# A change to a kernel

A Trainium2 kernel in raw Bass. Each change is traced through the code before it is run; then its result is given, and at the end why.

## The inputs

From the reference program:

~~~python
D_MODEL = 1024
BATCH = 1
SEQ = 256
DEPTH = 2
D_MIX = D_MODEL
POOL_WIDTH = D_MIX // 4
POOL_WINDOWS = (2, 4, 8, 16)
POOL_GROUP_DIM = POOL_WIDTH // len(POOL_WINDOWS)
NSA_WIDTH = D_MIX - POOL_WIDTH
N_Q_HEADS = 8
HEAD_DIM = NSA_WIDTH // N_Q_HEADS
N_KV_GROUPS = 2
HEADS_PER_GROUP = N_Q_HEADS // N_KV_GROUPS
KV_WIDTH = N_KV_GROUPS * HEAD_DIM
N_BRANCHES = 3
CMP_STRIDE = 16
CMP_BLOCK = 2 * CMP_STRIDE
SLC_BLOCK = 64
N_SELECT = 16
WINDOW = 512
Q_BLOCK = 128
D_FF = 2816
D_IN = POOL_WIDTH + NSA_WIDTH + 6 * KV_WIDTH + N_BRANCHES * N_Q_HEADS
ALPHA = (2.0 * DEPTH) ** 0.25
BETA = (8.0 * DEPTH) ** -0.25
LN_EPS = 1e-5
NEG_BIG = -1e30
SEL_BIG = 1e30
GRID_W = 64
CTX_LEN = 256
HEAD_DIM_2 = 64
A_Q_HEADS = 8
A_KV_HEADS = 2
B_HEADS = 4
B_KEY_DIM = 128
B_VAL_DIM = 128
HGRN_CHUNK = 32
C_HEADS = 16
NA_ROWS = 8
NA_COLS = 16
CONV_W = 3
ROPE_THETA = 10000.0
EPS = 1e-6
ATTN_SCALE = HEAD_DIM_2 ** -0.5
HGRN_SCALE = B_KEY_DIM ** -0.5
N_EVEN = (DEPTH + 1) // 2
def setup_inputs(seed=0):
    out = dict(first_inputs(seed))
    for name, value in second_inputs(seed + 1).items():
        if name != "x":
            out[name + "_2"] = value
    return out
def setup_inputs(seed=0):
    import zlib
    import numpy as np
    out = dict(_drawn_inputs(seed))
    spreads = {}
    factors = {'pool_scale': 8.0,
     'cmp_pos_k': 57.01,
     'cmp_pos_v': 8.0,
     'even_q_norm_2': 6.966,
     'even_k_norm_2': 8.0,
     'odd_rpb_2': 8.0,
     'ffn_conv_b_2': 4.206}
    for name, (base, spread) in spreads.items():
        noise = np.random.default_rng([zlib.crc32(name.encode()), seed]).standard_normal(out[name].shape)
        drawn = base * np.exp(spread * noise) if base else spread * noise
        out[name] = jnp.asarray(drawn.astype(out[name].dtype))
    for name, factor in factors.items():
        out[name] = (out[name] * factor).astype(out[name].dtype)
    return out
~~~

## The kernel

This version passes the check below. Parts that the changes do not touch are left out, as marked.

~~~python
from contextlib import ExitStack, contextmanager
import numpy as np
import concourse.bass as bass
from concourse import mybir
class Buffers:
    pass
class Unit:
    def __init__(self, q, key, n, bias, v, out):
        self.q, self.key, self.n, self.bias, self.v, self.out = q, key, n, bias, v, out
class Conv:
    def __init__(self, tap, bias):
        self.tap, self.bias = tap, bias
# ... lines 13 to 16 left out
AX = mybir.AxisListType
ds = bass.ds
P = 128
D = 1024
FT = D // P
S = 256
# ... lines 23 to 27 left out
BANK = 512
# ... lines 29 to 38 left out
KVW = NG * HD
STRIDE = 16
CBLK = 32
NC = S // STRIDE - 1
# ... lines 43 to 45 left out
HD2 = 64
GQ, GKV = 8, 2
BH = 4
HGRN_SCALE = 128 ** -0.5
BQ0 = GQ * HD2 + 2 * GKV * HD2
# ... lines 51 to 57 stand in the diff
NAC = 16
DY = 15
DX = 31
CONV = 3
CT = 2 * NF
# ... lines 63 to 73 left out
def shape_constants():
    c = {}
    eye = np.eye(P, dtype=np.float32)
    c["c_ident"] = eye
    c["c_alpha"] = (np.float32(ALPHA) * eye).astype(np.float32)
    i = np.arange(P)
    c["c_causal"] = np.where(i[None, :] <= i[:, None], 0.0, NEG).astype(np.float32)
    t = np.arange(S)
    ends = np.arange(NC) * STRIDE + CBLK - 1
    cm = np.where(ends[None, :] <= t[:, None], 0.0, NEG).astype(np.float32)
    c["c_cmp"] = cm.reshape(TT, P, NC).transpose(1, 0, 2).copy()
    c["c_any"] = (t >= ends[0]).astype(np.float32).reshape(TT, P).T.copy()
    band = np.zeros((S, len(POOL_WINDOWS), S), np.float32)
    for g, w in enumerate(POOL_WINDOWS):
        for tt in range(S):
            band[max(tt + 1 - w, 0):tt + 1, g, tt] = 1.0 / min(tt + 1, w)
        band[t, g, t] -= 1.0
    c["c_band"] = band.reshape(TT, P, len(POOL_WINDOWS), S).transpose(1, 0, 2, 3).copy()
    nf = HD2 // 4
    inv = 10000.0 ** (-np.arange(nf, dtype=np.float32) / np.float32(nf))
    ang = np.concatenate([(t // GW)[:, None] * inv, (t % GW)[:, None] * inv], axis=1).astype(np.float32)
    for name, f in (("c_cos", np.cos), ("c_sin", np.sin)):
# ... lines 96 to 115 stand in the diff
        for k in range(GW):
            x = k - q + NAC - 1 if start[q] <= k < start[q] + NAC else DX
            for r in range(2):
                pick[r, x, k, r, q] = 1.0
    c["c_pick"] = pick.reshape(2 * 32, GW, P).copy()
# ... lines 121 to 154 left out
def load_ahead(sp, s, ahead):
    for dst, src in ahead:
        sp.dma_start(dst, src).then_inc(s["ahead_in"], 16)
    if ahead:
        sp.wait_ge(s["ahead_in"], 16 * len(ahead))
# ... lines 160 to 228 left out
def ln_vector(dve, k, s, t, par_g, par_b):
    for tt in range(TT):
# ... lines 231 to 238 left out
        dve.scalar_tensor_tensor(t.shift[:, tt:tt + 1], t.mv[:, tt, 0:1], -1.0, t.rstd[:, tt:tt + 1], ALU.mult, ALU.mult).then_inc(s["ln_shift"], 1)
        dve.tensor_scalar(t.z[:, tt, 0:BANK], k.ps[:, 2 * tt, :], t.mv[:, tt, 0:1], t.rstd[:, tt:tt + 1], ALU.subtract,
                          ALU.mult).then_inc(s["z0_ready"], 1)
# ... lines 242 to 245 left out
    for tt in range(TT):
# ... lines 247 to 254 left out
def turned(k, f, bank=4):
    return k.ps[:, bank + f // 2, f % 2 * S:(f % 2 + 1) * S]
def turn_tensor(pe, k, s, z, sem, st=0, bank=4):
    for tt in range(TT):
# ... lines 259 to 265 left out
    def sb(name, shape):
        return ctx.enter_context(nc.sbuf_tensor(f"{name}_{nc.next_id()}", shape, F32))
# ... lines 268 to 276 left out
def post_scalar(act, k, s, t, st=0):
    if st == 0:
        act.activation(t.shift[:, 0:1], k.eps[:, 1:2], ACT.Sqrt)
    for tt in range(TT):
        made, at = st * TT + tt + 1, 4 * st + 2 * tt
# ... lines 282 to 287 left out
        act.activation(t.z[:, tt, BANK:D], k.ps[:, at + 1, :], ACT.Copy, scale=t.rstd[:, tt:tt + 1]).then_inc(s["z1_ready"], 1)
def post_scale(dve, k, s, t, st=0):
    for tt in range(TT):
        made, at = st * TT + tt + 1, 4 * st + 2 * tt
# ... lines 292 to 294 left out
        dve.tensor_scalar(t.z[:, tt, 0:BANK], k.ps[:, at, :], t.rstd[:, tt:tt + 1], None, ALU.mult).then_inc(s["z0_ready"], 1)
# ... lines 296 to 313 left out
def ffn_phase(nc, k, w_gate, w_up, w_down, src, ln=None, conv=None, post=None, mod=None, loaded=None, ahead=(), reloads=False):
# ... lines 315 to 319 left out
    with ExitStack() as ctx:
        def sb(name, shape, dt=F32):
            return ctx.enter_context(nc.sbuf_tensor(f"{name}_{nc.next_id()}", shape, dt))
# ... lines 323 to 338 left out
        with phase(nc, names) as (block, s):
# ... lines 340 to 379 left out
            def _(pe):
# ... lines 381 to 388 left out
                def first_gate_up():
                    for p, (wt, x) in enumerate(((gu_hi, x_hi), (gu_lo, x_hi), (gu_hi, x_lo))):
                        for a in range(2):
                            if p == 0:
                                pe.wait_ge(s["w_hi"], a + 1)
# ... lines 394 to 566 left out
def out_phase(nc, k, chunks, ln=None, post=None, ahead=(), stream=None, raw=None):
    names = ["w0_in", "w1_in", "w2_in", "hi_made", "lo_made", "chunk_done", "ahead_in"] + (LN_SEMS if ln else POST_SEMS)
    LAST = len(chunks) - 1
    SLOTS = 3
    with ExitStack() as ctx:
        def sb(name, shape):
            return ctx.enter_context(nc.sbuf_tensor(f"{name}_{nc.next_id()}", shape, F32R))
        w_hi, w_lo = sb("out_w_hi", [P, SLOTS, D]), sb("out_w_lo", [P, SLOTS, D])
# ... lines 575 to 640 left out
def mixer1_project(nc, k, m, w, l):
# ... lines 642 to 644 left out
    with ExitStack() as ctx:
        def sb(name, shape, dt=F32):
            return ctx.enter_context(nc.sbuf_tensor(f"{name}_{nc.next_id()}", shape, dt))
        w_q = sb("w_in_q", [P, FT, NH * HD])
        x_hi, x_lo = sb("mix_x_hi", [P, FT, S], F32R), sb("mix_x_lo", [P, FT, S], F32R)
        w_hi, w_lo = sb("mix_w_hi", [P, 2, FT, KVW], F32R), sb("mix_w_lo", [P, 2, FT, KVW], F32R)
# ... lines 651 to 661 left out
        with phase(nc, names) as (block, s):
# ... lines 663 to 683 left out
            def _(pe):
# ... lines 685 to 740 left out
                for g in range(NG):
                    last = pe.matmul(k.ps[0:NC, 7, g * HD:(g + 1) * HD], hidden[:, 1, g, :], w2[:, 1, :], start=True, stop=True,
                                     skip_group_check=True)
# ... lines 744 to 782 left out
            def _(dve):
# ... lines 784 to 801 left out
                for n in range(2):
                    lo(2 + n)
                    dve.wait_ge(s["feat_done"], n + 1)
                    for g in range(NG):
                        toks = k.ps[0:HD, 4 + n, g * S:(g + 1) * S].rearrange("d (b c) -> d c b", c=STRIDE)
                        for half in range(2):
                            c0 = half * STRIDE
# ... lines 809 to 816 left out
def mixer1_attend(nc, k, m, w, l):
    names = ["q_staged", "c_done", "c_max", "c_exp", "c_step", "c_ready", "ct_done", "ct_ready",
             "s_done", "max_ready", "e_ready", "rs_step", "p_ready", "t_done", "t_ready", "pv_done", "o_used", "out_w"]
    SET = [(g, tt) for g in range(NG) for tt in range(TT)]
    NS = len(SET)
    UNITS = SET * 2
    NU = len(UNITS)
    with ExitStack() as ctx:
        def sb(name, shape):
            return ctx.enter_context(nc.sbuf_tensor(f"{name}_{nc.next_id()}", shape, F32))
# ... lines 827 to 835 left out
        with phase(nc, names) as (block, s):
# ... lines 837 to 857 left out
            def _(pe):
                with pe.Fori(0, HPG // 2) as j:
                    def compressed(h):
# ... lines 861 to 863 left out
                        for u, (g, tt) in enumerate(SET):
                            pe.matmul(c_bank[:, u, :], q_st[:, h, g, tt * P:(tt + 1) * P], m.kc_T[:, g, :], start=True, stop=False,
                                      skip_group_check=True)
# ... lines 867 to 875 left out
                    def scores(u):
# ... lines 877 to 880 left out
                        for b, key in enumerate((m.ks_T, m.kw_T)):
                            pe.matmul(s_bank(u)[:, b, 0:n], q_st[:, u // NS, g, tt * P:(tt + 1) * P], key[:, g, 0:n], start=True, stop=False,
                                      skip_group_check=True)
                            last = pe.matmul(s_bank(u)[:, b, n - P:n], k.ident[:, :], k.causal[:, :], start=False, stop=True,
                                             skip_group_check=True)
# ... lines 886 to 995 left out
        def sb(name, shape):
            return ctx.enter_context(nc.sbuf_tensor(f"{name}_{nc.next_id()}", shape, F32))
# ... lines 998 to 1016 left out
        for at, name, plus in ((1, "pre_mix", 1.0), (2, "post_mix", 0.0), (4, "pre_ffn", 1.0), (5, "post_ffn", 0.0)):
# ... lines 1018 to 1025 left out
class Bias:
    PER = 5
# ... lines 1028 to 1041 left out
    def products(self, pe, k, s, banks):
        pe.wait_ge(s["rpb_ready"], 1)
        m = BIAS_ROWS * CH
        for n in banks:
            if n >= 4:
                pe.wait_ge(s["bias_used"], n - 3)
            for c in range(n * self.PER, min((n + 1) * self.PER, GW)):
                at = c % self.PER * m
# ... lines 1050 to 1060 left out
def prenorm_phase(nc, k, b, l, ffn, streams, ahead=(), first=False, bias=None):
    names = ["sq_done", "side_step", "acc_step", "acc_done", "sum_done", "std_done", "r_done", "diag_done", "spread", "scaled", "n_done", "ahead_in"]
    names += Bias.SEMS if bias else []
    c0, n = streams[0] * S, len(streams) * S
    NT = n // P
    BY_ACT = (2, 3, 0, 1, 5, 4)
    with ExitStack() as ctx:
        def sb(name, shape):
            return ctx.enter_context(nc.sbuf_tensor(f"{name}_{nc.next_id()}", shape, F32))
# ... lines 1070 to 1072 left out
        with phase(nc, names) as (block, s):
# ... lines 1074 to 1076 left out
            def affine(f, st):
                at = (3 if ffn else 0) * FT + f
# ... lines 1079 to 1113 left out
            def _(pe):
# ... lines 1115 to 1118 left out
                for tt in range(NT):
                    last = pe.matmul(k.ps[:, 0, tt:tt + 1], sq[:, 6, tt * P:(tt + 1) * P], k.eps[:, 2:3], start=True, stop=True,
                                     skip_group_check=True)
# ... lines 1122 to 1163 left out
    def sb(name, shape):
        return ctx.enter_context(nc.sbuf_tensor(f"{name}_{nc.next_id()}", shape, F32))
# ... lines 1166 to 1169 left out
    m.w_in = sb("gqa_w", [P, FT, BQ0])
# ... lines 1171 to 1178 left out
def gqa_project(nc, k, b, m, hgrn):
# ... lines 1180 to 1182 left out
    with ExitStack() as ctx:
        def sb(name, shape):
            return ctx.enter_context(nc.sbuf_tensor(f"{name}_{nc.next_id()}", shape, F32))
# ... lines 1186 to 1188 left out
        kd = sb("k_twice", [P, 2 * TT, GKV, 2, HD2])
# ... lines 1190 to 1253 left out
def soft_tensor(pe, k, s, a, units, base, extra, first_value):
    def scores(u):
        if u >= 3:
            pe.wait_ge(s["e_ready"], base + (u - 2))
        pe.matmul(k.ps[:, a.banks[u % 3], 0:units[u].n], units[u].q, units[u].key, start=True, stop=True).then_inc(s["s_done"], 1)
    def turn(u):
        pe.wait_ge(s["p_ready"], base + (u + 1))
# ... lines 1261 to 1265 left out
    def values(u):
# ... lines 1267 to 1269 left out
        for c, v in enumerate(units[u].v):
            last = pe.matmul(units[u].out, v, a.pt[:, u % 2, c, :], start=(c == 0), stop=(c == len(units[u].v) - 1),
                             skip_group_check=True)
        last.then_inc(s["pv_done"], 1)
# ... lines 1274 to 1282 left out
def soft_vector(dve, k, s, a, units, base, side=lambda u: None):
    nu = len(units)
    for u in range(nu + 1):
        if u < nu:
# ... lines 1287 to 1292 left out
            dve.reduce_max(a.nmax[:, u % 3:u % 3 + 1], k.ps[:, bank, 0:n], AX.X, negate=True).then_inc(s["max_ready"], 1)
        if u >= 1:
# ... lines 1295 to 1299 left out
            dve.tensor_scalar(e, e, a.rs[:, v % 3:v % 3 + 1], None, ALU.mult).then_inc(s["p_ready"], 1)
            side(v)
def soft_scalar(act, k, s, a, units, base, side=lambda u: None):
    nu = len(units)
    for u in range(nu + 2):
# ... lines 1305 to 1311 left out
        if u >= 2:
# ... lines 1313 to 1315 left out
            if v >= 2:
                act.wait_ge(s["pv_done"], base + (v - 1))
# ... lines 1318 to 1321 left out
    def sb(name, shape):
        return ctx.enter_context(nc.sbuf_tensor(f"{name}_{nc.next_id()}", shape, F32))
# ... lines 1324 to 1331 left out
def gqa_attend(nc, k, b, m, ahead):
    names = ["q_staged", "q_turned", "q_ready", "o_used", "ahead_in"] + SOFT_SEMS
    NP = GQ // GKV // 2
    with ExitStack() as ctx:
        def sb(name, shape):
            return ctx.enter_context(nc.sbuf_tensor(f"{name}_{nc.next_id()}", shape, F32))
# ... lines 1338 to 1340 left out
        with phase(nc, names) as (block, s):
# ... lines 1342 to 1362 left out
            def _(pe):
                with pe.Fori(0, NP) as j:
# ... lines 1365 to 1369 left out
                    def queries(u):
                        if u % (nu // GKV) == 0:
                            pe.wait_ge(s["q_ready"], j * 2 + (u // (nu // GKV) + 1))
# ... lines 1373 to 1380 left out
            def _(act):
                act.sem_inc(s["o_used"], 2)
                with act.Fori(0, NP) as j:
                    for g in range(GKV):
                        act.wait_ge(s["q_turned"], j * 2 + (g + 1))
                        act.activation(q_T[:, g, :], k.ps[:, 6 + g, :], ACT.Copy, scale=HD2 ** -0.5).then_inc(s["q_ready"], 1)
                    soft_scalar(act, k, s, a, units, j * nu)
                    for g in range(GKV):
                        act.wait_ge(s["pv_done"], j * nu + (g + 1) * (nu // GKV))
# ... lines 1390 to 1392 left out
def odd_attend(nc, k, b, w, wq, spare, ahead):
# ... lines 1394 to 1397 left out
    with ExitStack() as ctx:
        def sb(name, shape, dt=F32):
            return ctx.enter_context(nc.sbuf_tensor(f"{name}_{nc.next_id()}", shape, dt))
        h_hi, h_lo = sb("odd_h_hi", [P, FT, S + CTX], F32R), sb("odd_h_lo", [P, FT, S + CTX], F32R)
        w_hi, w_lo = (sb(f"odd_w_{x}", [P, 3, FT, 2, P], F32R) for x in ("hi", "lo"))
# ... lines 1403 to 1407 left out
        with phase(nc, names) as (block, s):
            w_in = [s["w0_in"], s["w1_in"]]
# ... lines 1410 to 1429 left out
            def _(sp):
                for n in range(2):
                    sp.sem_inc(w_in[n], 48)
                with sp.Fori(0, TURNS - 1) as j:
                    for n in range(2):
                        sp.wait_ge(s["w_lo"], j * 6 + (5 + n))
                        for part in range(3):
                            sp.dma_start(wq[n][:, part, :, :], cols[j * 2 + (n + 2), part]).then_inc(w_in[n], 16)
# ... lines 1438 to 1440 left out
            def _(pe):
                def body(j, more):
                    hl = ((w_hi, h_hi), (w_hi, h_lo), (w_lo, h_hi))
                    for i, (n, part) in enumerate(PARTS[:4]):
# ... lines 1445 to 1454 left out
                        last.then_inc(s["proj_done"], 1)
                    def values():
                        pe.wait_ge(s["w_lo"], j * 6 + 6)
                        for tt in range(2 * TT):
# ... lines 1459 to 1463 left out
                            if tt % 2:
                                last.then_inc(s["proj_done"], 1)
# ... lines 1466 to 1478 left out
            def _(dve):
                def split(i, turn):
                    n, part = PARTS[i]
                    dve.wait_ge(s["w_hi"], turn * 6 + (i + 1))
# ... lines 1483 to 1494 left out
            def _(act):
                def split(i, turn):
                    n, part = PARTS[i]
                    act.wait_ge(w_in[n], turn * 48 + 48)
                    act.activation(w_hi[:, part, :, n, :], wq[n][:, part, :, :], ACT.Copy).then_inc(s["w_hi"], 1)
                def body(j, more):
                    for n in range(2):
                        act.wait_ge(s["proj_done"], j * 6 + (2 * n + 1))
                        act.activation(q_T[:, n, :], k.ps[:, 6, 0:S], ACT.Copy, scale=HD2 ** -0.5).then_inc(s["proj_used"], 1)
                        act.wait_ge(s["proj_done"], j * 6 + (2 * n + 2))
                        act.activation(k_T[:, n, :], k.ps[:, 7, :], ACT.Copy).then_inc(s["proj_used"], 1)
                    for half in range(2):
                        act.wait_ge(s["proj_done"], j * 6 + (5 + half))
# ... lines 1508 to 1510 left out
                    act.wait_ge(s["pv_done"], j * nu + nu)
# ... lines 1512 to 1519 left out
def hgrn_buffers(nc, ctx, w):
    def sb(name, shape):
        return ctx.enter_context(nc.sbuf_tensor(f"{name}_{nc.next_id()}", shape, F32))
    m = Buffers()
# ... lines 1524 to 1530 stand in the diff
def hgrn_loads(m, w, i):
# ... lines 1532 to 1538 stand in the diff
    NU = 2 * TILES
    UNITS = [(d, tt) for d in range(2) for tt in range(TILES)]
    N9 = NLV + 2
    N8 = NLV + 1
    with ExitStack() as ctx:
        def sb(name, shape, dt=F32):
            return ctx.enter_context(nc.sbuf_tensor(f"{name}_{nc.next_id()}", shape, dt))
        wh, lvl, gain = m.wh, m.lvl, m.gain
        e = m.e[:, :, :].rearrange("p u (n t) -> p u n t", t=P)
        h_hi, h_lo = m.h_hi, m.h_lo
        w_hi, w_lo = sb("hgrn_w_hi", [P, FT, 2, P], F32R), sb("hgrn_w_lo", [P, FT, 2, P], F32R)
# ... lines 1550 to 1552 left out
        kk = sb("hgrn_k", [P, 2, TILES, P])
        ab = sb("hgrn_abs", [P, 2, TILES * P])
        g = ab[:, :, :].rearrange("p d (t n) -> p d t n", n=P)
        v = sb("hgrn_v", [P, TILES, P])
        sg = sb("hgrn_gate", [P, TILES, P])
        kd = sb("hgrn_kd", [P, 2, NLV, P])
# ... lines 1559 to 1579 stand in the diff
            def cross(d):
                l0, l1 = order(d, 0)
                c0, c1 = order(d, 1)
                key = lambda tt: ke[:, d * TILES + tt, :]
                qry = lambda tt: qs[:, d * TILES + tt, :]
                return [(c0, c1, key(c0), qry(c1)), (l0, l1, key(l0), qry(l1)),
                        (c0, l0, kx[:, d, :], qry(l0)), (c0, l1, kx[:, d, :], qx[:, d, :]),
                        (c1, l0, key(c1), qry(l0)), (c1, l1, key(c1), qx[:, d, :])]
            @block.sync
            def _(sp):
                with sp.Fori(0, BH - 1) as i:
                    sp.wait_ge(s["w_lo01"], i * 2 + 2)
                    sp.wait_ge(s["w_lo234"], i * 3 + 3)
                    for dst, src in hgrn_loads(m, w, i + 1):
                        sp.dma_start(dst, src).then_inc(s["w_in"], 16)
# ... lines 1595 to 1600 left out
            def _(pe):
                SPLITS = ((w_hi, h_hi), (w_hi, h_lo), (w_lo, h_hi))
                def part(h, n):
                    if n < 2:
                        pe.wait_ge(s["w_lo01"], h * 2 + (n + 1))
                    else:
                        pe.wait_ge(s["w_lo234"], h * 3 + 1)
                    for f in range(FT):
                        for p, (wt, x) in enumerate(SPLITS):
                            last = pe.matmul(k.ps[:, n, :], wt[:, f, n % 2, :], x[:, f, :], start=(f == 0 and p == 0), stop=(f == FT - 1 and p == 2))
                    last.then_inc(s["proj_done"], 1)
                def values_and_gates(h):
                    pe.wait_ge(s["w_lo234"], h * 3 + 3)
                    for tt in range(TILES):
                        for f in range(FT):
                            for p, (wt, x) in enumerate(SPLITS):
                                last = pe.matmul(k.ps[:, 3 + tt // 2, tt % 2 * 2 * P:(tt % 2 + 1) * 2 * P], x[:, f, tt * P:(tt + 1) * P],
                                                 wt[:, f, :, :].rearrange("p a n -> p (a n)"), start=(f == 0 and p == 0),
                                                 stop=(f == FT - 1 and p == 2), skip_group_check=True)
                        if tt % 2:
                            last.then_inc(s["proj_done"], 1)
                def decays_to_token_major(h):
                    for d in range(2):
                        pe.wait_ge(s["g_ready"], h * 2 + (d + 1))
                        for tt in range(TILES):
                            last = pe.transpose(k.ps[:, 5 + d, tt * P:(tt + 1) * P], g[:, d, tt, :], k.ident[:, :])
                        last.then_inc(s["g_turned"], 1)
                def tiles(i, more):
                    pe.matmul(k.ps[:, O, :], k.zero[:, :], k.x_T[:, 0, :], start=True, stop=False, skip_group_check=True)
                    pe.wait_ge(s["g_lo"], i * 2 + 2)
                    pe.wait_ge(s["q_ready"], i + 1)
                    pe.wait_ge(s["abs_ready"], i * 2 + 2)
                    def sums(u):
                        d, tt = UNITS[u]
                        if u >= 1:
                            pe.wait_ge(s["e_ready"], i * NU + u)
                        for c in range(3):
                            for p, part in enumerate((g_hi, g_lo)):
                                last = pe.matmul(CUM_PS[:, c, :], part[:, d, tt, :], cum[:, d, c, :], start=(p == 0), stop=(p == 1))
                        last.then_inc(s["cum_done"], 1)
                    def scores(u):
                        d, tt = UNITS[u]
                        pe.wait_ge(s["qk_q"], i * NU + (u + 1))
# ... lines 1644 to 1660 stand in the diff
                            sums(u)
                        if 1 <= u <= NU:
                            scores(u - 1)
                        if u == NU and more:
                            pe.wait_ge(s["e_ready"], i * NU + NU)
# ... lines 1666 to 1668 left out
                def cross_scores(i, d):
# ... lines 1670 to 1672 left out
                    for n, (_, _, key, qry) in enumerate(cross(d)):
                        last = pe.matmul(X_PS[:, n * P:(n + 1) * P], key, qry, start=True, stop=True, skip_group_check=True)
                    last.then_inc(s["x_done"], 1)
                def cross_values(i):
                    for d in range(2):
                        pe.wait_ge(s["x_used"], i * 2 + (d + 1))
                        for n, (src, dst, _, _) in enumerate(cross(d)):
                            last = pe.matmul(k.ps[:, O, dst * P:(dst + 1) * P], px[:, d, n, :], v[:, src, :], start=False,
                                             stop=(d == 1), skip_group_check=True)
                    last.then_inc(s["o_done"], 1)
                def turn_out(i):
                    pe.wait_ge(s["y_ready"], i + 1)
                    for tt in range(TILES):
                        last = pe.transpose(k.ps[:, O, tt * P:(tt + 1) * P], y[:, tt, :], k.ident[:, :])
                    last.then_inc(s["y_turned"], 1)
                def body(i, more):
                    tiles(i, more)
                    cross_scores(i, 0)
                    if more:
                        part(i + 1, 1)
                    cross_scores(i, 1)
                    if more:
                        part(i + 1, 2)
# ... lines 1696 to 1701 stand in the diff
                        decays_to_token_major(i + 1)
                    pe.wait_ge(s["y_used"], i + 1)
                for n in range(3):
                    part(0, n)
                values_and_gates(0)
                pe.wait_ge(s["cum_ready"], 1)
# ... lines 1708 to 1710 left out
            def _(act):
                def split(h, part):
                    if part >= 2:
                        act.wait_ge(s["proj_done"], h * 5 + (part - 1))
                    act.activation(w_hi[:, :, part % 2, :], wh[:, :, part, :], ACT.Copy).then_inc(s["w_hi"], 1)
                def queries(h):
                    act.wait_ge(s["proj_done"], h * 5 + 1)
                    act.activation(q[:, :, :].rearrange("p t d -> p (t d)"), k.ps[:, 0, :], ACT.Silu).then_inc(s["q_ready"], 1)
                def keys(h, d):
                    act.wait_ge(s["proj_done"], h * 5 + (2 + d))
                    act.activation(kk[:, d, :, :].rearrange("p t d -> p (t d)"), k.ps[:, 1 + d, :], ACT.Sigmoid, scale=-1.0)
                    act.activation(ab[:, d, :], k.ps[:, 1 + d, :], ACT.Abs).then_inc(s["abs_ready"], 1)
                def softplus(h):
                    act.wait_ge(s["abs_ready"], h * 2 + 2)
                    for d in range(2):
                        act.activation(ab[:, d, :], ab[:, d, :], ACT.Exp, scale=-1.0).then_inc(s["soft_step"], 1)
                    act.wait_ge(s["soft_step"], h * 4 + 2)
                    for d in range(2):
                        act.activation(ab[:, d, :], ab[:, d, :], ACT.Ln, bias=k.eps[:, 2:3]).then_inc(s["soft_step"], 1)
                def values_and_gates(h):
                    for n in range(2):
                        act.wait_ge(s["proj_done"], h * 5 + (4 + n))
                        both = k.ps[:, 3 + n, :].rearrange("p (t a d) -> p t a d", t=2, a=2)
                        act.activation(sg[:, 2 * n:2 * n + 2, :], both[:, :, 0, :], ACT.Silu)
                        act.activation(v[:, 2 * n:2 * n + 2, :], both[:, :, 1, :], ACT.Copy).then_inc(s["v_ready"], 1)
                def decays(h):
                    for d in range(2):
# ... lines 1738 to 1753 stand in the diff
                def norm(i):
                    act.wait_ge(s["o_done"], i + 1)
                    for tt in range(TILES):
                        last = act.activation(y[:, tt, :], k.ps[:, O, tt * P:(tt + 1) * P], ACT.Square, accum_out=ss[:, tt:tt + 1])
# ... lines 1758 to 1760 left out
                def body(i, more):
# ... lines 1762 to 1779 left out
                    act.activation(b.y_T[:, ds(i + BH, 1), :].rearrange("p a t -> p (a t)"), k.ps[:, O, :], ACT.Copy).then_inc(s["y_used"], 1)
                    if more:
                        decays(i + 1)
                for part in range(2):
                    split(0, part)
# ... lines 1785 to 1790 stand in the diff
                    split(0, 3 + d)
                    keys(0, d)
                softplus(0)
                values_and_gates(0)
# ... lines 1795 to 1797 left out
            def _(pool):
                def split(h):
                    for part in range(2):
                        pool.wait_ge(s["w_hi"], h * SPLIT + (part + 1))
                        pool.tensor_tensor(w_lo[:, :, part, :], wh[:, :, part, :], w_hi[:, :, part, :].bitcast(F32), ALU.subtract).then_inc(s["w_lo01"], 1)
                def body(i, more):
                    pool.wait_ge(s["abs_ready"], i * 2 + 2)
                    pool.wait_ge(s["q_scaled"], i + 1)
                    for u in range(NU):
                        d, tt = UNITS[u]
                        pool.wait_ge(s["e_ready"], i * NU + (u + 1))
                        if u >= 2:
# ... lines 1810 to 1817 stand in the diff
                heads(pool, body)
            @block.vector
            def _(dve):
                def split(h, part):
                    dve.wait_ge(s["w_hi"], h * SPLIT + (part + 1))
                    dve.tensor_tensor(w_lo[:, :, part % 2, :], wh[:, :, part, :], w_hi[:, :, part % 2, :].bitcast(F32), ALU.subtract).then_inc(s["w_lo234"], 1)
# ... lines 1824 to 1828 left out
                def queries(h):
                    dve.wait_ge(s["q_ready"], h + 1)
                    q_all = q[:, :, :].rearrange("p t d -> p (t d)")
                    dve.tensor_scalar(q_all, q_all, HGRN_SCALE, None, ALU.mult).then_inc(s["q_scaled"], 1)
                def decays(h):
                    for d in range(2):
                        dve.wait_ge(s["soft_step"], h * 4 + (3 + d))
                        dve.scalar_tensor_tensor(g[:, d, :, :].rearrange("p t d -> p (t d)"), k.ps[:, 1 + d, :], 0.0, ab[:, d, :], ALU.min,
                                                 ALU.subtract).then_inc(s["g_ready"], 1)
                def gates(h):
                    dve.wait_ge(s["v_ready"], h * 2 + 2)
                    dve.tensor_tensor(sg[:, :, :], sg[:, :, :], gain[:, :].unsqueeze(1).broadcast_to([P, TILES, P]), ALU.mult).then_inc(s["gate_ready"], 1)
                def tiles(i):
                    dve.wait_ge(s["q_scaled"], i + 1)
                    def probs(u):
# ... lines 1844 to 1854 stand in the diff
                            dve.wait_ge(s["e_ready"], i * NU + (u + 1))
                            end = P - 1 if d == 0 else 0
# ... lines 1857 to 1867 stand in the diff
                        dve.tensor_scalar(kx[:, d, :], ke[:, d * TILES + c0, :], tot[:, d * TILES + c1:d * TILES + c1 + 1], None, ALU.mult)
                        dve.tensor_scalar(qx[:, d, :], qs[:, d * TILES + l1, :], tot[:, d * TILES + l0:d * TILES + l0 + 1], None,
                                          ALU.mult).then_inc(s["x_ready"], 1)
                def norm(i):
# ... lines 1872 to 1874 left out
                    dve.wait_ge(s["gate_ready"], i + 1)
                    for tt in range(TILES):
                        last = dve.scalar_tensor_tensor(y[:, tt, :], k.ps[:, O, tt * P:(tt + 1) * P], r[:, tt:tt + 1], sg[:, tt, :],
                                                        ALU.mult, ALU.mult)
                    last.then_inc(s["y_ready"], 1)
                def body(i, more):
# ... lines 1881 to 1884 left out
                        for part in range(2, SPLIT):
                            split(i + 1, part)
                    norm(i)
                    if more:
# ... lines 1889 to 1894 stand in the diff
                decays(0)
                gates(0)
                decays_lo(0)
                heads(dve, body)
OUT_SLOTS = 4
def out_both_phase(nc, k, b, l, stream, raw):
    names = ["w0_in", "w1_in", "w2_in", "w3_in", "hi_made", "lo_made"] + POST_SEMS
    SLOTS = OUT_SLOTS
    BEHIND = 3
    with ExitStack() as ctx:
        def sb(name, shape, dt=F32R):
            return ctx.enter_context(nc.sbuf_tensor(f"{name}_{nc.next_id()}", shape, dt))
        w_hi, w_lo = sb("both_w_hi", [P, FT, D]), sb("both_w_lo", [P, FT, D])
# ... lines 1908 to 1911 left out
        with phase(nc, names) as (block, s):
# ... lines 1913 to 1920 left out
            def _(pe):
                for st in range(2):
                    for n in range(FT):
# ... lines 1924 to 1929 left out
                        for tt in range(TT):
                            at = st * S + tt * P
# ... lines 1932 to 1939 left out
            def _(act):
                for n in range(FT):
                    act.activation(y_hi[:, n, :], b.y_T[:, n, :], ACT.Copy)
                    act.wait_ge(s[f"w{n % SLOTS}_in"], n // SLOTS * 16 + 16)
                    act.activation(w_hi[:, n, :], raw[:, n % SLOTS, :], ACT.Copy).then_inc(s["hi_made"], 1)
# ... lines 1945 to 1947 left out
            def _(dve):
                for n in range(FT):
                    dve.wait_ge(s["hi_made"], n + 1)
                    dve.tensor_tensor(y_lo[:, n, :], b.y_T[:, n, :], y_hi[:, n, :].bitcast(F32), ALU.subtract)
                    dve.tensor_tensor(w_lo[:, n, :], raw[:, n % SLOTS, :], w_hi[:, n, :].bitcast(F32), ALU.subtract).then_inc(s["lo_made"], 1)
# ... lines 1953 to 1956 left out
        def sb(stack, name, shape):
            return stack.enter_context(nc.sbuf_tensor(f"{name}_{nc.next_id()}", shape, F32))
# ... lines 1959 to 2006 left out
def build(nc, w, out):
    with ExitStack() as ctx:
        def sb(name, shape):
            return ctx.enter_context(nc.sbuf_tensor(f"{name}_{nc.next_id()}", shape, F32))
        k = Buffers()
        k.ps = ctx.enter_context(nc.psum_tensor("ps", [P, 8, BANK], F32))
# ... lines 2013 to 2044 left out
        with nc.Fori(0, DEPTH) as l:
# ... lines 2046 to 2048 left out
            with ExitStack() as inner:
# ... lines 2050 to 2052 left out
                w_in = w["w_in"].rearrange("l (f p) n -> l p f n", p=P)[l]
# ... lines 2054 to 2107 left out
~~~

## The check

Each version is built for the chip and then run in the instruction-level simulator with its race detector on. The run must end, and the outputs must be finite and agree with the reference within bounds. A version can fail by a data race, a semaphore race, a deadlock, NaN or inf, wrong values, a read of memory that it has not written, or a refusal by the build. The simulator fills memory that was never written with NaN and refuses most reads of bytes that still belong to an earlier tile.

## Change 1, to the kernel above

~~~diff
--- before.py
+++ after.py
@@ -51,7 +51,10 @@
 LEVELS = (1, 2, 4, 8, 16, 32, 64)
 NLV = len(LEVELS)
 CUM = (NLV + 2) * P
-NSC = (NLV + 1) * P
+SUB = 32
+NSUB = sum(2 * h <= SUB for h in LEVELS) + 1
+NDIAG = NSUB * SUB
+NSC = NDIAG + SUB + 2 * SUB
 GW = 64
 NROW = S // GW
 CH = 16
@@ -96,20 +99,22 @@
         c[name] = f(ang).astype(np.float32).reshape(TT, P, 2 * nf).transpose(1, 0, 2).copy()
     u, tc = i[:, None], i[None, :]
     cum = np.zeros((2, P, NLV + 2, P), np.float32)
-    msk = np.zeros((2, P, NLV + 1, P), np.float32)
+    msk = np.zeros((2, P, NDIAG), np.float32)
+    local = i[:, None] // SUB * SUB + np.arange(SUB)[None, :]
     for n, h in enumerate(LEVELS):
         mid = tc // (2 * h) * 2 * h + h
         late = tc % (2 * h) >= h
         cum[0, :, n + 1] = np.where(late, (u >= mid) & (u <= tc), (u > tc) & (u < mid))
         cum[1, :, n + 1] = np.where(late, (u >= mid) & (u < tc), (u >= tc) & (u < mid))
         same = u // (2 * h) == tc // (2 * h)
-        msk[0, :, n] = same & (u % (2 * h) < h) & late
-        msk[1, :, n] = same & (u % (2 * h) >= h) & ~late
+        if 2 * h <= SUB:
+            for d, pairs in enumerate((same & (u % (2 * h) < h) & late, same & (u % (2 * h) >= h) & ~late)):
+                msk[d, :, n * SUB:(n + 1) * SUB] = np.take_along_axis(pairs, local, 1)
     cum[0, :, 0], cum[0, :, NLV + 1] = u > tc, u <= tc
     cum[1, :, 0], cum[1, :, NLV + 1] = u < tc, u >= tc
-    msk[:, :, NLV] = eye
+    msk[:, :, NDIAG - SUB:NDIAG] = np.take_along_axis(eye, local, 1)
     c["c_cum"] = cum.transpose(1, 0, 2, 3).reshape(P, 2, CUM).copy()
-    c["c_lvl"] = msk.transpose(1, 0, 2, 3).reshape(P, 2, NSC).copy()
+    c["c_lvl"] = msk.transpose(1, 0, 2).copy()
     start = np.clip(np.arange(GW) - NAC // 2, 0, GW - NAC)
     pick = np.zeros((2, 32, GW, 2, GW), np.float32)
     for q in range(GW):
@@ -1524,7 +1529,7 @@
     m.h_hi, m.h_lo = (ctx.enter_context(nc.sbuf_tensor(f"hgrn_h_{x}_{nc.next_id()}", [P, FT, S + CTX], F32R)) for x in ("hi", "lo"))
     m.wh = sb("hgrn_w", [P, FT, 5, P])
     m.e = sb("hgrn_e", [P, 2, CUM])
-    m.lvl = sb("hgrn_lvl", [P, 2, NSC])
+    m.lvl = sb("hgrn_lvl", [P, 2, NDIAG])
     m.gain = sb("hgrn_gain", [P, P])
     loads = [(m.e[:, :, :], w["c_cum"]), (m.lvl[:, :, :], w["c_lvl"]), (m.gain[:, :], w["hgrn_out_norm_2"].broadcast_to([P, P]))]
     return m, loads + hgrn_loads(m, w, 0)
@@ -1532,7 +1537,7 @@
     cols = w["even_w_in_2"][0][:, BQ0:BQ0 + 5 * BH * P].rearrange("(f p) (a i n) -> i a p f n", p=P, a=5, n=P)
     return [(m.wh[:, :, part, :], cols[i, part]) for part in range(5)]
 def hgrn_phase(nc, k, b, w, m, ahead):
-    names = ["ahead_in", "cum_ready", "w_in", "w_hi", "w_lo01", "w_lo234", "side_done", "proj_done", "q_ready", "q_scaled", "gate_ready", "abs_ready", "soft_step", "g_ready", "v_ready", "g_turned",
+    names = ["ahead_in", "cum_ready", "w_in", "w_hi", "w_lo01", "w_lo234", "side_q", "side_k", "ends_ready", "p_zeroed", "proj_done", "q_ready", "q_scaled", "gate_ready", "abs_ready", "soft_step", "g_ready", "v_ready", "g_turned",
              "g_hi", "g_lo", "cum_done", "e_ready", "qk_q", "qk_k", "sc_done", "masked", "p_ready", "pv_done", "x_ready", "x_done", "x_used",
              "o_done", "sq_done", "std_done", "r_step", "y_ready", "y_turned", "y_used"]
     TILES = 2 * TT
@@ -1559,21 +1564,24 @@
         qd = sb("hgrn_qd", [P, 2, NLV, P])
         ke = sb("hgrn_ke", [P, NU, P])
         qs = sb("hgrn_qs", [P, NU, P])
-        pm = sb("hgrn_pm", [P, 2, N8, P])
-        pr = sb("hgrn_p", [P, 2, P])
+        pm = sb("hgrn_pm", [P, 2, NDIAG])
+        pr = sb("hgrn_p", [P, 2, 2, P])
         tot = sb("hgrn_tot", [P, NU])
         kx = sb("hgrn_kx", [P, 2, P])
         qx = sb("hgrn_qx", [P, 2, P])
-        px = pm[:, :, 0:6, :]
+        px = sb("hgrn_px", [P, 2, 6, P])
         ss, std, r = sb("hgrn_ss", [P, TILES]), sb("hgrn_std", [P, TILES]), sb("hgrn_r", [P, TILES])
         y = sb("hgrn_y", [P, TILES, P])
         with phase(nc, names) as (block, s):
             flat = k.ps[:, :, :].rearrange("p b n -> p (b n)")
             CUM_PS = k.ps[:, 0:3, 0:CUM // 3]
             SPLIT = 5
-            SC_PS = flat[:, 3 * BANK:3 * BANK + N8 * P]
+            SC_PS = k.ps[:, 3, 0:NSC]
             X_PS = flat[:, 5 * BANK:5 * BANK + 6 * P]
             O = 7
+            def ends(d, at, h):
+                early, late = slice(at, at + h), slice(at + h, at + 2 * h)
+                return (early, late) if d == 0 else (late, early)
             def order(d, stream):
                 tiles = (0, 1) if stream == 0 else (2, 3)
                 return tiles if d == 0 else tiles[::-1]
@@ -1644,17 +1652,26 @@
                         pe.wait_ge(s["qk_k"], i * NU + (u + 1))
                         if u >= 1:
                             pe.wait_ge(s["masked"], i * NU + u)
+                            pe.wait_ge(s["ends_ready"], i * NU + u)
                         else:
                             pe.wait_ge(s["v_ready"], i * 2 + 2)
-                        for n in range(NLV):
-                            pe.matmul(SC_PS[:, n * P:(n + 1) * P], kd[:, u % 2, n, :], qd[:, u % 2, n, :], start=True, stop=True,
+                        for n in range(NSUB):
+                            for i4 in range(P // SUB):
+                                b4 = slice(i4 * SUB, (i4 + 1) * SUB)
+                                key, qry = (kd[:, u % 2, n, b4], qd[:, u % 2, n, b4]) if n < NSUB - 1 else (kk[:, d, tt, b4], q[:, tt, b4])
+                                pe.matmul(SC_PS[b4, n * SUB:(n + 1) * SUB], key, qry, start=True, stop=True, skip_group_check=True)
+                        for i2 in range(2):
+                            key, qry = ends(d, 2 * i2 * SUB, SUB)
+                            pe.matmul(SC_PS[key, NDIAG:NDIAG + SUB], kd[:, u % 2, NLV - 2, key], qd[:, u % 2, NLV - 2, qry], start=True, stop=True,
                                       skip_group_check=True)
-                        pe.matmul(SC_PS[:, NLV * P:N8 * P], kk[:, d, tt, :], q[:, tt, :], start=True, stop=True,
+                        key, qry = ends(d, 0, 2 * SUB)
+                        pe.matmul(SC_PS[key, NDIAG + SUB:NSC], kd[:, u % 2, NLV - 1, key], qd[:, u % 2, NLV - 1, qry], start=True, stop=True,
                                   skip_group_check=True).then_inc(s["sc_done"], 1)
                     def values(u):
                         d, tt = UNITS[u]
                         pe.wait_ge(s["p_ready"], i * NU + (u + 1))
-                        pe.matmul(k.ps[:, O, tt * P:(tt + 1) * P], pr[:, u % 2, :], v[:, tt, :], start=False, stop=False,
+                        pe.wait_ge(s["ends_ready"], i * NU + (u + 1))
+                        pe.matmul(k.ps[:, O, tt * P:(tt + 1) * P], pr[:, d, u % 2, :], v[:, tt, :], start=False, stop=False,
                                   skip_group_check=True).then_inc(s["pv_done"], 1)
                     for u in range(NU + 2):
                         if u < NU:
@@ -1696,6 +1713,7 @@
                     cross_values(i)
                     if more:
                         pe.wait_ge(s["masked"], i * NU + NU)
+                        pe.wait_ge(s["ends_ready"], i * NU + NU)
                         values_and_gates(i + 1)
                     turn_out(i)
                     if more:
@@ -1738,16 +1756,28 @@
                         act.wait_ge(s["g_turned"], h * 2 + (d + 1))
                         act.activation(g_hi[:, d, :, :].rearrange("p t d -> p (t d)"), k.ps[:, 5 + d, :], ACT.Copy).then_inc(s["g_hi"], 1)
                 def tiles(i, more):
+                    def score_ends(u):
+                        d = UNITS[u][0]
+                        act.wait_ge(s["sc_done"], i * NU + (u + 1))
+                        if u >= 2:
+                            act.wait_ge(s["pv_done"], i * NU + (u - 1))
+                        for at, h, c0 in ((0, SUB, NDIAG), (2 * SUB, SUB, NDIAG), (0, 2 * SUB, NDIAG + SUB)):
+                            key, qry = ends(d, at, h)
+                            last = act.activation(pr[key, d, u % 2, qry], SC_PS[key, c0:c0 + h], ACT.Copy)
+                        last.then_inc(s["ends_ready"], 1)
                     for u in range(NU):
                         act.wait_ge(s["cum_done"], i * NU + (u + 1))
                         if u >= 2:
-                            act.wait_ge(s["qk_q"], i * NU + (u - 1))
-                            act.wait_ge(s["side_done"], i * NU + (u - 1))
+                            act.wait_ge(s["side_q"], i * NU + (u - 1))
+                            act.wait_ge(s["side_k"], i * NU + (u - 1))
                         act.activation(m.e[:, u % 2, :].rearrange("p (b n) -> p b n", b=3), CUM_PS, ACT.Exp).then_inc(s["e_ready"], 1)
+                        if u >= 1:
+                            score_ends(u - 1)
                         if more and u == 5:
                             act.wait_ge(s["w_in"], i * 80 + 80)
                             for part in range(2):
                                 split(i + 1, part)
+                    score_ends(NU - 1)
                 def cross_scores(i, d):
                     act.wait_ge(s["x_done"], i * 2 + (d + 1))
                     act.activation(px[:, d, :, :].rearrange("p n t -> p (n t)"), X_PS, ACT.Copy).then_inc(s["x_used"], 1)
@@ -1785,6 +1815,7 @@
                 for d in range(2):
                     last = act.activation(cum[:, d, :, :].rearrange("p b n -> p (b n)"), m.e[:, d, :], ACT.Copy)
                 last.then_inc(s["cum_ready"], 1)
+                act.wait_ge(s["p_zeroed"], 1)
                 queries(0)
                 split(0, 2)
                 for d in range(2):
@@ -1810,8 +1841,7 @@
                             pool.wait_ge(s["sc_done"], i * NU + (u - 1))
                         pool.tensor_tensor(kd[:, u % 2, :, :], e[:, u % 2, 1:N8, :], kk[:, d, tt, :].unsqueeze(1).broadcast_to([P, NLV, P]),
                                            ALU.mult).then_inc(s["qk_k"], 1)
-                        pool.tensor_tensor(ke[:, u, :], e[:, u % 2, 0, :], kk[:, d, tt, :], ALU.mult)
-                        pool.tensor_tensor(qs[:, u, :], e[:, u % 2, N8, :], q[:, tt, :], ALU.mult).then_inc(s["side_done"], 1)
+                        pool.tensor_tensor(ke[:, u, :], e[:, u % 2, 0, :], kk[:, d, tt, :], ALU.mult).then_inc(s["side_k"], 1)
                     if more:
                         split(i + 1)
                 split(0)
@@ -1844,11 +1874,14 @@
                         dve.wait_ge(s["sc_done"], i * NU + (u + 1))
                         if u >= 2:
                             dve.wait_ge(s["p_ready"], i * NU + (u - 1))
-                        dve.tensor_tensor(pm[:, u % 2, :, :].rearrange("p n t -> p (n t)"), SC_PS, lvl[:, UNITS[u][0], :], ALU.mult).then_inc(s["masked"], 1)
+                        dve.tensor_tensor(pm[:, u % 2, :], SC_PS[:, 0:NDIAG], lvl[:, UNITS[u][0], :], ALU.mult).then_inc(s["masked"], 1)
                         dve.wait_ge(s["masked"], i * NU + (u + 1))
                         if u >= 2:
                             dve.wait_ge(s["pv_done"], i * NU + (u - 1))
-                        dve.reduce_sum(pr[:, u % 2, :], pm[:, u % 2, :, :].rearrange("p n t -> p t n"), AX.X).then_inc(s["p_ready"], 1)
+                        for i4 in range(P // SUB):
+                            b4 = slice(i4 * SUB, (i4 + 1) * SUB)
+                            last = dve.reduce_sum(pr[b4, UNITS[u][0], u % 2, b4], pm[b4, u % 2, :].rearrange("p (n t) -> p t n", t=SUB), AX.X)
+                        last.then_inc(s["p_ready"], 1)
                     for u in range(NU + 1):
                         if u < NU:
                             d, tt = UNITS[u]
@@ -1857,11 +1890,12 @@
                             dve.tensor_copy(tot[:, u:u + 1], e[:, u % 2, N9 - 1, end:end + 1])
                             dve.tensor_tensor(qd[:, u % 2, :, :], e[:, u % 2, 1:N8, :], q[:, tt, :].unsqueeze(1).broadcast_to([P, NLV, P]),
                                               ALU.mult).then_inc(s["qk_q"], 1)
+                            dve.tensor_tensor(qs[:, u, :], e[:, u % 2, N8, :], q[:, tt, :], ALU.mult).then_inc(s["side_q"], 1)
                         if u >= 1:
                             probs(u - 1)
                 def cross_operands(i):
-                    dve.wait_ge(s["qk_q"], i * NU + NU)
-                    dve.wait_ge(s["side_done"], i * NU + NU)
+                    dve.wait_ge(s["side_q"], i * NU + NU)
+                    dve.wait_ge(s["side_k"], i * NU + NU)
                     for d in range(2):
                         l0, l1 = order(d, 0)
                         c0, c1 = order(d, 1)
@@ -1889,6 +1923,7 @@
                         decays(i + 1)
                         gates(i + 1)
                         decays_lo(i + 1)
+                dve.memset(pr[:, :, :, :], 0.0).then_inc(s["p_zeroed"], 1)
                 queries(0)
                 for part in range(2, SPLIT):
                     split(0, part)
~~~

### Trace

1. Hunks in order.
 - Constants: SUB=32, NSUB=6, NDIAG=192, NSC=288.
 - `shape_constants`: the masks become [2,128,192], gathered by `local`.
 - `m.lvl` shrinks to [P,2,192].
 - Semaphores: `side_done` goes; `side_q`, `side_k`, `ends_ready` and `p_zeroed` come.
 - Buffers: `pm` [P,2,192], `pr` [P,2,2,P], `px` its own [P,2,6,P]; `SC_PS` is bank 3, columns 0:288; `ends` is added.
 - PE: scores become 32-column blocks and one 64-column block, with waits on `ends_ready` in scores, values and before `values_and_gates`.
 - ACT: `score_ends` is added, the `side_*` waits change, and it waits on `p_zeroed`.
 - Pool: the `qs` multiply is removed.
 - DVE: a masked product over 192 columns, four `reduce_sum` calls, the `qs` multiply, and a memset of `pr`.

2. Constants. Levels with 2h<=32 are 1, 2, 4, 8, 16, so NSUB=5+1=6, NDIAG=192 and NSC=192+32+64=288. A bank holds 512 fp32, so `SC_PS` stays in bank 3. For row u=70, `local` gives columns 64..95, and mask column n*32+j is pair (70,64+j). `pairs` and `eye` are both 128x128, so `np.take_along_axis` returns 128x32. The identity block occupies 160:192, which is n=5. The constant ends as [P,2,192], matching `m.lvl`.

3. Do the blocks cover the old sum? Levels 0..4 and the identity lie inside aligned 32-blocks. Level index 5 (`NLV - 2`, h=32), d=0, has keys 0:32 with queries 32:64, and keys 64:96 with queries 96:128. `ends(0,0,32)` and `ends(0,64,32)` return exactly those. For d=1 the old mask takes late keys and early queries, and `ends` returns `(late, early)`. Level 6 pairs 0:64 with 64:128, swapped for d=1. ACT copies 32 columns from 192 for both h=32 blocks on disjoint partitions, and 64 columns from 224. The sum is covered in both directions.

4. Are the small matmuls legal? `kd[:, u % 2, n, b4]` is K=128, M=32, and the output starts at 0, 32, 64 or 96. The h=32 keys start at a multiple of 32 and the h=64 keys at 0 or 64. The Trainium skill's TensorE page takes the column tile from the output's start partition at those offsets. Every group has one matmul with start and stop, so clearing written bits in a bank and quadrant damages no partial sum. All use the full row span, so the row-tile collision does not arise. Outputs and operands are fp32.

5. Is every byte of `pr` written before PE reads 128x128? DVE writes four diagonal blocks and ACT writes the three end blocks. The remainder is the opposite triangle, which comes from `dve.memset(pr[:, :, :, :], 0.0).then_inc(s["p_zeroed"], 1)`. The buffer is split by d, so a d=1 block never dirties the d=0 zeros. ACT waits for `p_zeroed` before `queries(0)`, and DVE `queries(0)` waits for that ACT result, so both writers follow the memset. The memset precedes every DVE wait in that startup sequence, so no startup cycle forms. DVE and ACT blocks never overlap in both partition and column.

6. Reuse of `pr`. At u=2 both writers wait `pv_done` >= i*8+1, released by `values(0)`; at u=7 they wait i*8+6, from `values(5)`. For u=0 of the next head, ACT has passed `o_done` in `norm(i)` and DVE has consumed the normalized chain. `values(u)` waits both `p_ready` and `ends_ready`. Only the last of four reductions increments; they are on one strict FIFO VectorE queue, and that increment follows them all.

7. `SC_PS` reuse. `scores(1)` waits `masked` 1 and `ends_ready` 1; `scores(7)` waits 7 and 7 (plus 8i). `values_and_gates(i+1)` overwrites bank 3 only after both reach i*8+8. The u=0 case is ordered through that path and `v_ready`.

8. Does the new ACT work close a cycle? ACT trip u publishes `e_ready` u+1 before `score_ends(u-1)`. PE trip u does `sums(u)`, then `scores(u-1)`, which needs `ends_ready` u-1, already supplied by ACT trip u-1. At u=3 ACT waits `sc_done` 3 and `pv_done` 1; PE issued `values(0)` in trip 2. At the tail, `score_ends(7)` waits `sc_done` 8, and `scores(7)` precedes `part(i+1,0)`. `values(7)` then gets `ends_ready` 8. The ACT split at u=5 needs weights loaded after the previous split, not a later score. No cycle.

9. The moved `qs` multiply. DVE has `e_ready` and `q_scaled`, and increments `side_q` after its last read of the `e` slot. ACT at u=2 waits `side_q` 1 and `side_k` 1 before refilling slot 0; at u=7 it waits 6 and 6. The earlier `tot` and `qd` reads precede on the same DVE queue. `cross_operands` waits `side_q` and `side_k` 8 before reading `qs`, `ke` and `tot`. Could q be overwritten for the next head while `qs` reads it? The exact place of ACT's next `queries` is in omitted lines; the old Pool multiply also followed the score-operand increment. The printed lines likely leave `q` ordered there.

10. `px` no longer aliases `pm`. ACT fills all six 128-column pieces for each d, then increments `x_used`; PE waits for that count before reading. Storage changes per partition: `lvl` -6656 B, `pm` -6656 B, `pr` +1024 B, `px` +6144 B. The net is -6144 B.

11. Bank access. After one `sc_done`, DVE reads `SC_PS[:, 0:NDIAG]` while ACT may read `SC_PS[key, c0:c0 + h]`, both in bank 3 and shared quadrants. Nothing between `sc_done` and these reads orders them. Columns 0:192 and 192:288 are disjoint and both accesses are reads, so no value is raced. The Trainium skill's PSUM page nevertheless says two different engines reading one bank and quadrant at once can raise `PSUM_COLLISION` on silicon. Whether the described simulator reports read against read is not settled by these lines. This remains the one open exposure.

12. Forecast weighing. Masks, zero coverage, slot counts and deadlock paths close. The riskiest memory access is ACT's partial write of `pr`, closed by `p_zeroed`, `pv_done` and `ends_ready`. The unordered bank-3 reads keep a real chance of B, but they conflict on no bytes and every PE write is ordered after both. A pass is somewhat more likely in the simulator.

Verdict before the run: it passes the check (chance of passing: 62 in 100).

### Result

The version failed with a data race.

~~~text
PsumBankConflict: PSUM bank conflict (core 0): Activation READ(ps) and the earlier DVE READ(ps) both use PSUM bank 3, partitions 0-31, and nothing orders them: the earlier instruction is DVE instruction #1122 and engine Activation is only synchronized with DVE instructions through #1117.
Prior Instruction I-7772 : DVE TensorTensor wait:S[sc_done_6106]>=R[DVE_tmp_7759] out=[dt.float32@hgrn_pm_6071_set:[[384, 128], [1, 192]]] in=[dt.float32@ps_set+1536:[[4096, 128], [1, 192]], dt.float32@hgrn_lvl_5046_set:[[384, 128], [1, 192]]] op=AluOpType.mult  update:S[masked_6107]++1
Current Instruction I-7374 : ACT Activation wait:S[sc_done_6106]>=R[Activation_tmp_7365] out=[dt.float32@hgrn_p_6072_set+32:[[512, 32], [1, 32]]] in=[dt.float32@ps_set+1728:[[4096, 32], [1, 32]], 0, 1, 0] func=ActivationFunctionType.Copy 
~~~

## Trying a fix

Step 11 found this: I-7772, the DVE masked product, reads bank 3 columns 0:192; I-7374, the ACT copy, reads from +1728, column 192, partitions 0-31. Both wait only on `sc_done`. ACT must also wait for this unit's `masked`, which follows the DVE read.

~~~diff
--- before.py
+++ after.py
@@ -1760,4 +1760,5 @@
                         d = UNITS[u][0]
                         act.wait_ge(s["sc_done"], i * NU + (u + 1))
+                        act.wait_ge(s["masked"], i * NU + (u + 1))
                         if u >= 2:
                             act.wait_ge(s["pv_done"], i * NU + (u - 1))
~~~

ACT now reads bank 3 after DVE for the same unit, and the next DVE read follows PE's wait on `ends_ready`, so both directions close. DVE raises `masked` before its own `pv_done` wait; unit u needs only `e_ready` u+2, which ACT raises before `score_ends(u)`, so no printed cycle forms. No space is added. A hidden second fault in the reused buffers is the remaining risk, and it weighs little. Chance of passing: 88 in 100.

The patched version passed the check.

The run confirms that the added wait orders the two bank-3 readers; the patched version was not run on a chip. It cures the fault by giving up the overlap of ACT's end copies with DVE's product. The forecast's "unit u needs only `e_ready` u+2" is false: DVE's product also waits for `sc_done` u+1, and unit 7, in trip 8, has no `e_ready` wait of its own. The printed lines still show no cycle. The lines that place PE's `values` calls are left out, so for their order the claim rests on the run that passed.

## Why change 1 failed

The rule, stated by the Trainium skill's PSUM page, is that two engines may not use one bank in the same 32-partition quadrant at once, read against read included. Before the change DVE alone read the score banks after `sc_done`, and PE rewrote them after `masked`. A chip is exposed too: the page measures `PSUM_COLLISION` for overlapping ScalarE and VectorE reads, disjoint columns included. The failing version was not run on one.

The trace in hindsight. Step 11 found the exact pair and then discounted it: "Columns 0:192 and 192:288 are disjoint and both accesses are reads, so no value is raced." The inference is false by the Trainium skill's PSUM page, where colliding readers mostly get wrong values and disjoint columns do not help. Step 11 restricted the page's rule to silicon and left open whether the check might be laxer; the run shows that its race detector reports this pair of reads, and the patched version, which orders them, passed.

Step 12 then rated as a mere chance an order that is missing on every schedule, and forecast a pass. Step 2 accepted 288 columns in one bank as a space question only. The recounted sizes in steps 2 and 10 are right.

To carry over. When a change lets a second engine access a PSUM bank, compare bank and 32-partition quadrant, not columns, and find what orders the two engines' accesses, directly or through a third engine, even where both only read. Two waits on the same producer's semaphore do not by themselves order the two readers.
